# A change to a kernel

A Trainium2 kernel in Tile. Each change is traced through the code before it is run; then its result is given, and at the end why.

## The inputs

From the reference program:

~~~python
D_MODEL = 1024
BATCH = 1
SEQ = 1024
DEPTH = 2
CHUNK = 64
N_MIXERS = 2
EPS = 1e-6
RET_HEADS = 4
RET_QK_DIM = D_MODEL // RET_HEADS
RET_V_DIM = 2 * D_MODEL // RET_HEADS
RET_QK_WIDTH = RET_HEADS * RET_QK_DIM
RET_WIDTH = RET_HEADS * RET_V_DIM
ROPE_BASE = 10000.0
ATT_HEADS = 16
ATT_HEAD_DIM = 2 * D_MODEL // ATT_HEADS
ATT_WIDTH = ATT_HEADS * ATT_HEAD_DIM
LEFT_CHUNKS = 8
BAND = (LEFT_CHUNKS + 1) * CHUNK
MAX_REL = 2 * CHUNK
N_RET_LAYERS = (DEPTH + 1) // 2
N_ATT_LAYERS = DEPTH // 2
DEPTH_2 = 1
POOL_WINDOWS = (2, 4, 8, 16)
POOL_WIDTH = D_MODEL // 2
POOL_GROUP = POOL_WIDTH // len(POOL_WINDOWS)
N_HEADS = 8
QK_NOPE = 64
QK_ROPE = 32
QK_HEAD = QK_NOPE + QK_ROPE
V_HEAD = 64
ATTN_WIDTH = N_HEADS * V_HEAD
Q_LORA = D_MODEL // 4
KV_LORA = D_MODEL // 8
MIX_WIDTH = POOL_WIDTH + ATTN_WIDTH
IN_SPLITS = (POOL_WIDTH, POOL_WIDTH, Q_LORA, KV_LORA, QK_ROPE, ATTN_WIDTH)
IN_WIDTH = sum(IN_SPLITS)
ROPE_THETA = 10000.0
Q_BLOCK = 128
def setup_inputs(seed=0):
    out = dict(first_inputs(seed))
    for name, value in second_inputs(seed + 1).items():
        if name != "x":
            out[name + "_2"] = value
    return out
def setup_inputs(seed=0):
    import zlib
    import numpy as np
    out = dict(_drawn_inputs(seed))
    spreads = {}
    factors = {'att_q_g': 8.0,
     'att_k_g': 8.0,
     'att_rel_bias': 2.772,
     'ada_b_2': 6.256,
     'norm_g_2': 6.959,
     'pool_scale_2': 8.0,
     'g_q_lat_2': 8.0,
     'w_uq_2': 5.587,
     'g_kv_lat_2': 8.0,
     'g_qnorm_2': 8.0,
     'g_knorm_2': 8.0}
    for name, (base, spread) in spreads.items():
        noise = np.random.default_rng([zlib.crc32(name.encode()), seed]).standard_normal(out[name].shape)
        drawn = base * np.exp(spread * noise) if base else spread * noise
        out[name] = __import__('jax').numpy.asarray(drawn.astype(out[name].dtype))
    for name, factor in factors.items():
        out[name] = (out[name] * factor).astype(out[name].dtype)
    return out
~~~

## The kernel

This version passes the check below. Parts that the changes do not touch are left out, as marked.

~~~python
import math
from contextlib import ExitStack
import numpy as np
import concourse.bass as bass
import concourse.tile as tile
from concourse import mybir
from concourse.masks import make_identity
from concourse._compat import with_exitstack
F32 = mybir.dt.float32
F32R = mybir.dt.float32r
I32 = mybir.dt.int32
AF = mybir.ActivationFunctionType
ALU = mybir.AluOpType
AX = mybir.AxisListType
DRAM = bass.MemoryType.DRAM
PSUM = bass.MemoryType.PSUM
P = 128
S = 1024
D = 1024
NT = S // P
KB = D // P
EPS = 1e-6
BIG = 1e30
TWO_PI = 2.0 * math.pi
MAGIC = 12582912.0
_INS = ["x", "c", "positions", "norm_g", "ada_w", "ada_b", "ret_w_in", "ret_gn_g", "ret_w_out", "att_w_in",
# ... lines 27 to 29 left out
def _split_const(v, bits, n):
    parts = []
    for _ in range(n - 1):
        e = math.floor(math.log2(abs(v)))
        q = 2.0 ** (e - bits + 1)
        part = math.floor(v / q) * q
        parts.append(part)
        v -= part
    parts.append(float(np.float32(v)))
    return parts
PI_PARTS = _split_const(TWO_PI, 8, 4)
def _shape_consts():
    gam = 1.0 - 2.0 ** (-5.0 - np.arange(4, dtype=np.float64))
    j = np.arange(P)[:, None]
    i = np.arange(P)[None, :]
    dec = np.zeros((4, P, 3, P), np.float32)
    for h in range(4):
# ... lines 47 to 54 left out
    edge = np.ones((4, 16), np.float32)
    for gi, w in enumerate((2, 4, 8, 16)):
        for t in range(8):
            lo, hi = max(t - w // 2, 0), t + (w - w // 2)
            edge[gi, t] = w / (hi - lo)
            tt = S - 8 + t
            lo, hi = tt - w // 2, min(tt + (w - w // 2), S)
            edge[gi, 8 + t] = w / (hi - lo)
    return {"k_dec": dec, "k_inv0": inv0, "k_inv2": inv2, "k_edge": edge.reshape(1, 64)}
_CONSTS = _shape_consts()
GAMMA = [1.0 - 2.0 ** (-5.0 - h) for h in range(4)]
@with_exitstack
def trio_kernel(ctx: ExitStack, tc: tile.TileContext, a: dict, out: bass.AP):
    nc = tc.nc
    uid = [0]
    def nm(s):
        uid[0] += 1
        return f"{s}_{uid[0]}"
    hp = ctx.enter_context(tc.tile_pool(name="hp", bufs=16))
    gp = ctx.enter_context(tc.tile_pool(name="gp", bufs=1))
    pst = {}
    dp = ctx.enter_context(tc.tile_pool(name="dp", bufs=1, space=DRAM))
    PS_MAIN = {"pj": 3, "ot": 1, "b1": 2, "b2": 1}
    PS_ATT = {"ot": 1, "b1": 3, "b2": 2}
    def open_psum(cfg):
        g = tc.tile_pool(name=nm("ps"), bufs=1, space=PSUM, reuse_waits="tile")
        pst["guard"], pst["ps"], pst["cfg"] = g, g.__enter__(), cfg
    def close_psum():
        pst["guard"].__exit__(None, None, None)
    def bank(tag="pj"):
        return pst["ps"].tile([P, 512], F32, tag=tag, name=nm(tag), bufs=pst["cfg"][tag])
    def bank2():
        return pst["ps"].tile([P, 2, 512], F32, tag="b2", name=nm("b2"), bufs=pst["cfg"]["b2"])
    open_psum(PS_MAIN)
    def f5(cols=512):
        return gp.tile([P, 512], F32, tag="f5", name=nm("f5"), bufs=6)[:, :cols]
    def col(n, name):
        return gp.tile([P, n], F32, tag=name, name=nm(name))
    def small(n, tag="sml"):
        return gp.tile([P, n], F32, tag=tag, name=nm(tag), bufs=8)
    ident = gp.tile([P, P], F32, tag="ident", name="ident")
    make_identity(nc, ident)
    ones = gp.tile([P, P], F32, tag="ones", name="ones")
# ... lines 98 to 102 left out
    def tt(eng, o, i0, i1, op):
        eng.tensor_tensor(o, i0, i1, op=op)
    def sub_lo(eng, lo, src, hi):
        return eng.tensor_tensor(lo, src, hi.bitcast(F32), op=ALU.subtract)
    def rows_to_cols(dst, dram_rows, n, raw=False):
        r = gp.tile([32, P], F32, tag="rows", name=nm("rows"), bufs=2)
        nc.sync.dma_start(r[:n], dram_rows)
        ps = bank("b1")
        nc.tensor.transpose(ps[:, :n], r[:n, :], ident[:n, :n])
        nc.vector.tensor_copy(dst, ps[:, :n])
    def rstd_of(dst, ssq, inv_n, n):
        t = small(8)
        nc.gpsimd.tensor_scalar(t[:, :n], ssq, inv_n, EPS, op0=ALU.mult, op1=ALU.add)
        nc.gpsimd.tensor_tensor(dst, t[:, :n], nhalf[:, :n], op=ALU.pow)
    def stage(shape):
        return gp.tile(shape, F32, tag="wst", name=nm("wst"), bufs=2)
    def w_tile(shape):
        return (gp.tile(shape, F32R, tag="whi", name=nm("whi"), bufs=4),
                gp.tile(shape, F32R, tag="wlo", name=nm("wlo"), bufs=4))
    def split_w(st, shape, eng=None):
        hi, lo = w_tile(shape)
        nc.scalar.copy(hi, st)
        sub_lo(eng or nc.gpsimd, lo, st, hi)
        return hi, lo
    def load_w(src):
        for k0 in range(0, KB, 4):
            st = stage([P, 4, 256])
            dst = st if len(src.shape) == 3 else st.rearrange("p k (s n) -> p k s n", s=2)
            if len(src.shape) == 3:
                nc.sync.dma_start(dst, src[:, k0:k0 + 4])
            else:
                for s_ in range(2):
                    nc.sync.dma_start(dst[:, :, s_], src[:, k0:k0 + 4, s_])
            for k1 in range(0, 4, 2):
                yield k0 + k1, split_w(st[:, k1:k1 + 2, :], [P, 2, 256])
    def wcols(w, c0):
        return w.rearrange("(k p) n -> p k n", p=P)[:, :, c0:c0 + 256]
    def drain(g):
        for _ in g:
            pass
    def merge(ga, ta, gb, tb, rest=False):
        done_a = done_b = 0.0
        while True:
            first = done_a / ta <= done_b / tb
            c = next(ga if first else gb, None)
            if c is None:
                if not rest:
                    drain(gb if first else ga)
                return
            if first:
                done_a += c
            else:
                done_b += c
    def chain(*gens):
        for g in gens:
            yield from g
    def proj_t(hT, src, done):
        bg_slot()
        wt = list(load_w(src))
        for half in range(2):
            tk = slice(half * 512, half * 512 + 512)
            ps = [bank() for _ in range(2)]
            for k0, (hi, lo) in wt:
                for cb in range(2):
                    cs = slice(cb * P, cb * P + P)
                    for k in (k0, k0 + 1):
                        hh, hl = hT[k]
                        nc.tensor.matmul(ps[cb], hi[:, k - k0, cs], hh[:, tk], start=(k == 0), stop=False)
                        nc.tensor.matmul(ps[cb], hi[:, k - k0, cs], hl[:, tk], start=False, stop=False)
                        nc.tensor.matmul(ps[cb], lo[:, k - k0, cs], hh[:, tk], start=False, stop=(k == KB - 1))
                        yield 0.65
            done(half, ps)
    def proj_n(hT, src, done):
        bg_slot()
        wt = list(load_w(src))
        for th in range(2):
            ps = [bank().rearrange("p (t c) -> p t c", t=2) for _ in range(2)]
            for k0, (hi, lo) in wt:
                for t4 in range(4):
                    t = 4 * th + t4
                    tk = slice(t * P, t * P + P)
                    o = ps[t4 // 2][:, t4 % 2, :]
                    for k in (k0, k0 + 1):
                        hh, hl = hT[k]
                        nc.tensor.matmul(o, hh[:, tk], hi[:, k - k0, :], start=(k == 0 and t % 2 == 0), stop=False)
                        nc.tensor.matmul(o, hh[:, tk], lo[:, k - k0, :], start=False, stop=False)
                        nc.tensor.matmul(o, hl[:, tk], hi[:, k - k0, :], start=False,
                                         stop=(k == KB - 1 and t % 2 == 1))
                    yield 0.65
                    if k0 == KB - 2 and t % 2 == 1:
                        done(2 * th + t4 // 2, ps[t4 // 2])
    def silu_cols(c_ap, name):
        cc = col(8, name)
        rows_to_cols(cc, c_ap.rearrange("o (k p) -> (o k) p", p=P), 8)
        th = small(8)
        nc.scalar.activation(th, cc, AF.Tanh, scale=0.5)
        cs = col(8, name + "s")
        nc.vector.scalar_tensor_tensor(cs, th, 1.0, cc, op0=ALU.add, op1=ALU.mult)
        nc.vector.tensor_scalar(cs, cs, 0.5, None, op0=ALU.mult)
        return cs
    def ada_chunk(cs, w, b, c0, alloc=None, eng=None):
        acc = gp.tile([P, 512], F32, tag="acc", name=nm("acc"), bufs=2)
        src = w.rearrange("(k p) n -> p k n", p=P)
        for k2 in range(4):
            st = alloc() if alloc else gp.tile([P, 2, 512], F32, tag="ast", name=nm("ast"), bufs=1)
            (eng or nc.sync).dma_start(st, src[:, 2 * k2:2 * k2 + 2, c0:c0 + 512])
            for i in range(2):
                k = 2 * k2 + i
                if k == 0:
                    nc.vector.tensor_scalar(acc, st[:, 0, :], cs[:, 0:1], None, op0=ALU.mult)
                else:
                    nc.vector.scalar_tensor_tensor(acc, st[:, i, :], cs[:, k:k + 1], acc, op0=ALU.mult, op1=ALU.add)
        br = (alloc() if alloc else gp.tile([P, 2, 512], F32, tag="ast", name=nm("ast"), bufs=1))[0:1, 0, :]
# ... lines 216 to 218 left out
    def ada_cols(acc):
        ps = bank("b1")
        for i in range(4):
            nc.tensor.matmul(ps[:, i:i + 1], acc[:, i * P:i * P + P], ones[:, 0:1], start=True, stop=True)
        return ps
    mods = {}
    def ada_prep(l, c_ap, g_ap):
        mods[l] = dict(cs=silu_cols(c_ap, f"c{l}"), A=col(8, f"A{l}"), B=col(8, f"B{l}"), ng=col(8, f"ng{l}"))
        rows_to_cols(mods[l]["ng"], g_ap.rearrange("o (k p) -> (o k) p", p=P), 8)
    def ada_col_steps(l, w, b, alloc=None, eng=None):
        m = mods[l]
        for c in range(2):
            sl = slice(4 * c, 4 * c + 4)
            acc = ada_chunk(m["cs"], w, b, 1024 + 512 * c, alloc, eng)
            yield
            ps = ada_cols(acc)
            nc.vector.scalar_tensor_tensor(m["A"][:, sl], ps[:, :4], 1.0, m["ng"][:, sl], op0=ALU.add, op1=ALU.mult)
            acc = ada_chunk(m["cs"], w, b, 512 * c, alloc, eng)
            yield
            ps = ada_cols(acc)
            nc.vector.tensor_copy(m["B"][:, sl], ps[:, :4])
    def ada_gate_steps(l, w, b, gscale=1.0):
        g = gp.tile([P, D], F32, tag="gate", name=nm("gate"))
        mods[l]["gate"] = g
        for c in range(2):
            acc = ada_chunk(mods[l]["cs"], w, b, 2048 + 512 * c)
            yield
            ps = bank("b1")
            nc.tensor.matmul(ps, ones, acc, start=True, stop=True)
            nc.scalar.activation(g[:, 512 * c:512 * c + 512], ps, AF.Copy, scale=gscale)
    bg = []
    bg_n = [0]
    def bg_slot():
        bg_n[0] += 1
        if bg_n[0] % 3 == 0:
            while bg:
                try:
                    next(bg[0])
                    break
                except StopIteration:
                    bg.pop(0)
    def bg_flush():
        while bg:
            for _ in bg.pop(0):
                pass
    def alloc_hT():
        return [(hp.tile([P, S], F32R, tag="h", name=nm("hh")), hp.tile([P, S], F32R, tag="h", name=nm("hl")))
                for _ in range(KB)]
    def norm_pair(pool, l, hT, xts, tp):
# ... lines 268 to 270 left out
        for i, xt in enumerate(xts):
            xn = pool.tile([P, D], F32, tag="xn", name=nm("xn"), bufs=2)
# ... lines 273 to 279 left out
        for k2 in range(KB // 2):
# ... lines 281 to 285 left out
            for kk in range(2):
                k = 2 * k2 + kk
                tmp = f5(256)
                A, B = m["A"][:, k:k + 1], m["B"][:, k:k + 1]
                nc.vector.tensor_scalar(tmp, ps[:, kk, :], A, B, op0=ALU.mult, op1=ALU.add)
                nc.scalar.copy(hT[k][0][:, tk], tmp)
                sub_lo(nc.gpsimd, hT[k][1][:, tk], tmp, hT[k][0][:, tk])
    def load_wout(src, nk, c, colscale, alloc, wt, eng=None):
        cs = slice(512 * c, 512 * c + 512)
        for kp in range(nk // 2):
            st = stage([P, 2, 512])
            nc.sync.dma_start(st, src[:, 2 * kp:2 * kp + 2, cs])
            for i in range(2):
                k = 2 * kp + i
                hi, lo = alloc(k)
                if colscale is None:
                    nc.scalar.copy(hi, st[:, i, :])
                    sub_lo(eng or nc.vector, lo, st[:, i, :], hi)
                else:
                    sc = colscale[:, k:k + 1]
                    nc.scalar.activation(hi, st[:, i, :], AF.Copy, scale=sc)
                    nc.vector.scalar_tensor_tensor(lo, st[:, i, :], sc, hi.bitcast(F32),
                                                   op0=ALU.mult, op1=ALU.subtract)
                wt.append((hi, lo))
            yield 1.0
    def hp_page(k):
        t = hp.tile([P, 2, 512], F32R, tag="h", name=nm("wo"))
        return t[:, 0, :], t[:, 1, :]
    def out_rows(nk, wt, ys, ytile, t, done):
        ps = bank()
        for k4 in range(nk // 4):
# ... lines 317 to 326 left out
        done(t, ps)
    def out_first(l, w_out, nk, ys, x_src, x_dst, colscale, env):
        wt = []
        drain(load_wout(w_out.rearrange("(k p) n -> p k n", p=P), nk, 0, colscale, hp_page, wt))
        def done(t, ps):
            rows = slice(t * P, t * P + P)
            tmp = f5()
            nc.vector.tensor_tensor(tmp, ps, mods[l]["gate"][:, 0:512], op=ALU.mult)
            xo = f5()
            nc.sync.dma_start(xo, x_src[rows, 0:512])
            nc.vector.tensor_tensor(xo, xo, tmp, op=ALU.add)
            nc.scalar.dma_start(x_dst[rows, 0:512], xo)
        for t in range(NT):
            yield from out_rows(nk, wt, ys, lambda: env["yt"](), t, done)
    def out_second(l, w_out, nk, ys, x_src, x_dst, colscale, nxt, first, env):
        cs = slice(512, 1024)
        with tc.tile_pool(name=nm("po"), bufs=1, reuse_waits="tile") as po:
            def alloc(k):
                if k < 4:
                    return w_tile([P, 512])
                t = po.tile([P, 2, 512], F32R, tag="ow", name=nm("ow"), bufs=12)
                return t[:, 0, :], t[:, 1, :]
            env["yt"] = lambda: po.tile([P, 2, 4, P], F32R, tag="yt", name=nm("yt"), bufs=6)
# ... lines 350 to 354 left out
            def done(t, ps):
                rows = slice(t * P, t * P + P)
                tmp = f5()
                nc.vector.tensor_tensor(tmp, ps, mods[l]["gate"][:, cs], op=ALU.mult)
# ... lines 359 to 364 left out
                xt = po.tile([P, D], F32, tag="xt", name=nm("xt"), bufs=2)
# ... lines 366 to 375 left out
    def trig(ang, cos, sin, k):
        for _ in range(2):
            nc.vector.tensor_scalar(k, ang, 1.0 / TWO_PI, MAGIC, op0=ALU.mult, op1=ALU.add)
            nc.vector.tensor_scalar(k, k, -MAGIC, None, op0=ALU.add)
            for c in PI_PARTS:
                nc.vector.scalar_tensor_tensor(ang, k, -c, ang, op0=ALU.mult, op1=ALU.add)
        nc.vector.tensor_scalar(ang, ang, 3.1415925, -3.1415925, op0=ALU.min, op1=ALU.max)
        nc.scalar.activation(sin, ang, AF.Sin)
        nc.scalar.activation(k, ang, AF.Abs)
        nc.scalar.activation(cos, k, AF.Sin, scale=-1.0, bias=halfpi[:, 0:1])
    x0 = a["x"][0]
    xs = [dp.tile([S, D], F32, name=f"xs{i}") for i in range(2)]
    ys = [[dp.tile([P, 2, nk, P], F32, name=f"ys{l}_{t}") for t in range(NT)] for l, nk in enumerate((16, 16, 8))]
    ada_prep(0, a["c"], a["norm_g"][0:1])
    cos2 = gp.tile([P, NT, 16], F32, tag="cos2", name="cos2")
    sin2 = gp.tile([P, NT, 16], F32, tag="sin2", name="sin2")
    hT = alloc_hT()
    with tc.tile_pool(name="l0", bufs=1, reuse_waits="tile") as lp:
        cosT = lp.tile([P, S], F32, tag="cs", name="cosT", bufs=2)
        sinT = lp.tile([P, S], F32, tag="cs", name="sinT", bufs=2)
        sg_st = [dp.tile([S, 512], F32, name=f"sg0_{h}") for h in range(4)]
        def qk_tile(dt=F32R):
            return lp.tile([P, S], dt, tag="qk", name=nm("qk"), bufs=8)
# ... lines 399 to 404 left out
        ab = lp.tile([P, 16], F32, tag="ab", name="ab")
        rows_to_cols(ab, a["ada_b"][0:1, 0:2048].rearrange("o (k p) -> (o k) p", p=P), 16)
        nc.vector.tensor_scalar(ab[:, 8:16], ab[:, 8:16], 1.0, None, op0=ALU.add)
        def ada_part(c):
            sl = slice(4 * c, 4 * c + 4)
            for c0 in (1024, 0):
                acc = gp.tile([P, 512], F32, tag="acc", name=nm("acc"), bufs=2)
                src = a["ada_w"][0].rearrange("(k p) n -> p k n", p=P)
                c0 += 512 * c
                for k2 in range(4):
                    st = lp.tile([P, 2, 512], F32, tag="v", name=nm("ada0"), bufs=8)
# ... lines 416 to 419 left out
                            nc.vector.tensor_scalar(acc, st[:, 0, :], m["cs"][:, 0:1], None, op0=ALU.mult)
                        else:
                            nc.vector.scalar_tensor_tensor(acc, st[:, i, :], m["cs"][:, k:k + 1], acc,
                                                           op0=ALU.mult, op1=ALU.add)
# ... lines 424 to 446 left out
        def turn_x(k, q4, ps):
            for i in range(4):
                nc.tensor.transpose(ps[:, i * P:i * P + P], x_tiles[4 * q4 + i][:, k * P:k * P + P], ident)
            tmp = f5()
            A, B = m["A"][:, k:k + 1], m["B"][:, k:k + 1]
            if q4 and k >= 4:
                nc.vector.tensor_scalar(tmp, ps, A, B, op0=ALU.mult, op1=ALU.add)
            else:
                nc.scalar.activation(tmp, ps, AF.Identity, scale=A, bias=B)
            tk = slice(512 * q4, 512 * q4 + 512)
            nc.scalar.copy(hT[k][0][:, tk], tmp)
            return sub_lo(nc.vector if q4 or k % 2 else nc.gpsimd, hT[k][1][:, tk], tmp, hT[k][0][:, tk])
# ... lines 459 to 465 left out
        def gate_proj(h):
            for c in range(2):
                def done(tp, ps, c=c):
                    th = f5().rearrange("p (t c) -> p t c", t=2)
                    nc.scalar.activation(th, ps, AF.Tanh, scale=0.5)
                    nc.vector.scalar_tensor_tensor(th, th, 1.0, ps, op0=ALU.add, op1=ALU.mult)
                    nc.sync.dma_start(
                        sg_st[h][256 * tp:256 * tp + 256, 256 * c:256 * c + 256].rearrange("(t p) c -> p t c", p=P), th)
                yield from proj_n(hT, wcols(w, 4096 + 512 * h + 256 * c), done)
        def qkv_proj(h, res):
# ... lines 476 to 492 left out
            vt = [(lp.tile([P, 2, 512], F32R, tag="v", name=nm("vh"), bufs=8),
                   lp.tile([P, 2, 512], F32R, tag="v", name=nm("vl"), bufs=8)) for _ in range(4)]
            for c in range(2):
                cs = slice(256 * c, 256 * c + 256)
                def done(tp, ps, cs=cs):
                    nc.scalar.copy(vt[tp][0][:, :, cs], ps)
                    sub_lo(nc.vector, vt[tp][1][:, :, cs], ps, vt[tp][0][:, :, cs])
                yield from proj_n(hT, wcols(w, 2048 + 512 * h + 256 * c), done)
            res.append(vt)
        def retention(h, res):
            dec = lp.tile([P, 3, P], F32, tag="dec", name=nm("dec"))
            nc.sync.dma_start(dec, a["k_dec"][h])
            (q1, q2), (kk1, kk2), vt = res
            def score(p, j):
                qs = slice(256 * p, 256 * p + 256)
                js = slice(P * j, P * j + P)
                ps = bank("b1")[:, :256]
                for b, (kt, qt) in enumerate(((kk1, q1), (kk2, q2))):
                    nc.tensor.matmul(ps, kt[0][:, js], qt[0][:, qs], start=(b == 0), stop=False)
                    nc.tensor.matmul(ps, kt[0][:, js], qt[1][:, qs], start=False, stop=False)
                    nc.tensor.matmul(ps, kt[1][:, js], qt[0][:, qs], start=False, stop=(b == 1))
                i0 = 1 if j == 2 * p + 1 else 0
                cs = slice(P * i0, 256)
                st = f5(256)
                d0 = 2 * p + i0 - j
                f = 1.0 if d0 < 2 else GAMMA[h] ** (P * (d0 - 1))
                d1 = min(d0, 1)
                nc.vector.scalar_tensor_tensor(st[:, cs], ps[:, cs], f,
                                               dec[:, d1:d1 + 2 - i0, :].rearrange("p a b -> p (a b)"),
                                               op0=ALU.mult, op1=ALU.mult)
                sT = lp.tile([P, 2, 256], F32R, tag="sT", name=nm("sT"), bufs=4)
                nc.scalar.copy(sT[:, 0, cs], st[:, cs])
                sub_lo(nc.gpsimd, sT[:, 1, cs], st[:, cs], sT[:, 0, cs])
                return sT, i0
            def value(p, j, sT, i0, o):
                vh, vl = vt[j // 2]
                for i in range(i0, 2):
                    isl = slice(P * i, P * i + P)
                    last = j == 2 * p + i
                    nc.tensor.matmul(o[:, i, :], sT[:, 0, isl], vh[:, j % 2, :], start=(j == 0), stop=False)
                    nc.tensor.matmul(o[:, i, :], sT[:, 0, isl], vl[:, j % 2, :], start=False, stop=False)
                    nc.tensor.matmul(o[:, i, :], sT[:, 1, isl], vh[:, j % 2, :], start=False, stop=last)
# ... lines 535 to 549 left out
            def store(t, sg):
                ps = bank("ot")
                for b in range(4):
                    nc.tensor.transpose(ps[:, b * P:b * P + P], sg[:, b * P:b * P + P], ident)
                yo = lp.tile([P, 2, 512], F32R, tag="yo", name=nm("yo"), bufs=1)
                nc.scalar.copy(yo[:, 0, :], ps)
                sub_lo(nc.vector, yo[:, 1, :], ps, yo[:, 0, :])
                (nc.scalar if h == 3 else nc.sync).dma_start(
                    ys[0][t][:, :, 4 * h:4 * h + 4, :],
                    yo.bitcast(F32).rearrange("p a (k c) -> p a k c", k=4))
# ... lines 560 to 582 left out
        def gate_done(h, c):
            def done(tp, ps):
                th = f5().rearrange("p (t c) -> p t c", t=2)
                nc.scalar.activation(th, ps, AF.Tanh, scale=0.5)
                nc.vector.scalar_tensor_tensor(th, th, 1.0, ps, op0=ALU.add, op1=ALU.mult)
                nc.sync.dma_start(
                    sg_st[h][256 * tp:256 * tp + 256, 256 * c:256 * c + 256].rearrange("(t p) c -> p t c", p=P), th)
            return done
# ... lines 591 to 621 left out
        posi = lp.tile([P, S], I32, tag="v", name="posi", bufs=8)
        nc.sync.dma_start(posi, a["positions"].partition_broadcast(P))
        ang = lp.tile([P, S], F32, tag="v", name="ang", bufs=8)
        kk = lp.tile([P, S], F32, tag="v", name="kk", bufs=8)
# ... lines 626 to 628 left out
        pi2 = lp.tile([8, P], I32, tag="pi2", name="pi2")
        nc.sync.dma_start(pi2, a["positions_2"].rearrange("o (t p) -> (o t) p", p=P))
        pf2 = lp.tile([8, P], F32, tag="pf2", name="pf2")
        nc.vector.tensor_copy(pf2, pi2)
        ps = bank("b1")
# ... lines 634 to 649 left out
        for h in range(4):
# ... lines 651 to 655 left out
            else:
                bg_flush()
                env = {"left": 50.0, "yt": lambda: lp.tile([P, 2, 4, P], F32R, tag="cs", name=nm("yt"), bufs=2)}
# ... lines 659 to 667 left out
    rbd = dp.tile([16, P, 768], F32, name="rbd")
    rb1 = dp.tile([16, 768], F32, name="rb1")
    with tc.tile_pool(name="l1", bufs=1, reuse_waits="tile") as lp:
        rt = lp.tile([16, 768], F32, tag="s", name="rt", bufs=4)
        rr = lp.tile([16, 257], F32, tag="s", name="rr", bufs=4)
# ... lines 673 to 679 left out
        rows = gp.tile([32, P], F32, tag="rows", name=nm("rows"), bufs=2)
        nc.sync.dma_start(rows[0:1], a["att_q_g"])
        nc.sync.dma_start(rows[1:2], a["att_k_g"])
        ps = bank("b1")
# ... lines 684 to 691 left out
        def head_proj(h, res):
            hc = slice(h * P, h * P + P)
            tl = [(lp.tile([P, S], F32R, tag="qk", name=nm("qk"), bufs=8),
                   lp.tile([P, S], F32R, tag="qk", name=nm("qk"), bufs=8)) for _ in range(2)]
# ... lines 696 to 726 left out
            vh = lp.tile([P, NT, P], F32R, tag="v", name=nm("vh"), bufs=4)
            vl = lp.tile([P, NT, P], F32R, tag="v", name=nm("vl"), bufs=4)
            sgt = lp.tile([P, S], F32, tag="sg", name=nm("sg"), bufs=2)
            def done_vg(half, pvg):
                tk = slice(512 * half, 512 * half + 512)
                vf = f5()
                nc.scalar.copy(vf, pvg[0])
                th = f5()
                nc.scalar.activation(th, pvg[1], AF.Tanh, scale=0.5)
                nc.vector.scalar_tensor_tensor(sgt[:, tk], th, 1.0, pvg[1], op0=ALU.add, op1=ALU.mult)
                todo.append(lambda: trans_v(half, vf))
            def trans_v(half, vf):
                pt = bank("b1")
                for i in range(4):
                    nc.tensor.transpose(pt[:, i * P:i * P + P], vf[:, i * P:i * P + P], ident)
                vsl = slice(4 * half, 4 * half + 4)
                p4 = pt.rearrange("p (t c) -> p t c", t=4)
                nc.scalar.copy(vh[:, vsl, :], p4)
                sub_lo(nc.vector, vl[:, vsl, :], p4, vh[:, vsl, :])
# ... lines 746 to 760 left out
        def attention(h, res):
            (tl, (vh, vl), sgt) = res
            nb = lp.tile([P, 640], F32, tag="nb", name=nm("nb"), bufs=2)
# ... lines 764 to 769 left out
            def score(t):
                j0 = max(0, t - 4)
                n_k = (t + 1 - j0) * P
                ts_ = slice(t * P, t * P + P)
                sp = bank2()
                parts = [(0, n_k)] if n_k <= 512 else [(0, 320), (320, 640)]
                for i, (c0, c1) in enumerate(parts):
                    ksl = slice(j0 * P + c0, j0 * P + c1)
                    dst = sp[:, i, :c1 - c0]
                    nc.tensor.matmul(dst, qh[:, ts_], kh[:, ksl], start=True, stop=False)
                    nc.tensor.matmul(dst, qh[:, ts_], kl[:, ksl], start=False, stop=False)
                    nc.tensor.matmul(dst, ql[:, ts_], kh[:, ksl], start=False, stop=True)
                st = lp.tile([P, 640], F32, tag="s", name=nm("s"), bufs=4)
                mx = small(1, "m1")
                np_ = len(parts)
                w_ = n_k // np_
                nc.vector.tensor_tensor_reduce(
                    out=st[:, :n_k].rearrange("p (a b) -> p a b", a=np_), in0=sp[:, :np_, :w_],
                    in1=nb[:, 640 - n_k:].rearrange("p (a b) -> p a b", a=np_), scale=1.0, scalar=3e38,
                    op0=ALU.add, op1=ALU.min, accum_out=mx[:, 0:1])
                sm = small(1, "m2")
                nc.scalar.activation(st[:, :n_k], st[:, :n_k], AF.Exp, scale=-1.0, bias=mx[:, 0:1],
                                     accum_out=sm[:, 0:1])
                rv = small(1, "m3")
                nc.vector.reciprocal(rv, sm)
                nc.gpsimd.tensor_scalar(st[:, :n_k], st[:, :n_k], rv[:, 0:1], 1.0, op0=ALU.mult, op1=ALU.mult)
                probs[t] = (st, j0)
            def keys(p):
                return list(range(max(0, 2 * p - 4), 2 * p + 2))
            def turn(p, g):
# ... lines 800 to 809 left out
                pT = lp.tile([P, 2, 2, 256], F32R, tag="pT", name=nm("pT"), bufs=3)
# ... lines 811 to 814 left out
            def value(p, g):
# ... lines 816 to 825 left out
                if 2 * g + 2 == len(js):
                    yf = f5(256)
                    nc.vector.tensor_tensor(yf, ot, sgt[:, 256 * p:256 * p + 256], op=ALU.mult)
                    yo = lp.tile([P, 2, 256], F32R, tag="yo", name=nm("yo"), bufs=2)
# ... lines 830 to 847 left out
        for h in range(16):
# ... lines 849 to 857 left out
            else:
                bg_flush()
                env = {"left": 60.0, "yt": lambda: lp.tile([P, 2, 4, P], F32R, tag="qk", name=nm("yt"), bufs=8)}
# ... lines 861 to 868 left out
    sg2d = dp.tile([512, S], F32, name="sg2d")
    with tc.tile_pool(name="l2", bufs=1, reuse_waits="tile") as lp:
        glat = col(3, "glat")
        rows = gp.tile([32, P], F32, tag="rows", name=nm("rows"), bufs=2)
        nc.sync.dma_start(rows[0:2], a["g_q_lat_2"].rearrange("o (k p) -> (o k) p", p=P))
        nc.sync.dma_start(rows[2:3], a["g_kv_lat_2"])
        ps = bank("b1")
# ... lines 876 to 879 left out
        gqk = gp.tile([P, 2, 96], F32, tag="gqk", name="gqk")
        nc.sync.dma_start(gqk[:, 0, :], a["g_qnorm_2"].partition_broadcast(P))
        nc.sync.dma_start(gqk[:, 1, :], a["g_knorm_2"].partition_broadcast(P))
        edge = gp.tile([P, 64], F32, tag="edge", name="edge")
# ... lines 884 to 886 left out
        grow = gp.tile([2, 96], F32, tag="grow", name="grow")
        nc.sync.dma_start(grow[0:1], a["g_qnorm_2"])
        nc.sync.dma_start(grow[1:2], a["g_knorm_2"])
        ps = bank("b1")
# ... lines 891 to 896 left out
        def gain_tab(name, tab, which, c0):
            g_ = lp.tile([P, NT, 16], F32, tag=name, name=name)
            nc.vector.tensor_tensor(g_, tab, gqk[:, which, c0:c0 + 16].unsqueeze(1).to_broadcast([P, NT, 16]),
                                    op=ALU.mult)
            return g_
        qc1, qs2 = gain_tab("qc1", cos2, 0, 64), gain_tab("qs2", sin2, 0, 80)
        qs1, qc2 = gain_tab("qs1", sin2, 0, 64), gain_tab("qc2", cos2, 0, 80)
        latT = [(lp.tile([P, S], F32R, tag="lat", name=nm("lat"), bufs=6),
                 lp.tile([P, S], F32R, tag="lat", name=nm("lat"), bufs=6)) for _ in range(3)]
        kr = lp.tile([P, NT, 32], F32, tag="kr", name="kr")
        kss = lp.tile([P, NT], F32, tag="kss", name="kss")
        for part, c0 in enumerate((1024, 1280)):
            def done(tp, ps, part=part):
# ... lines 910 to 921 left out
                for i in range(2):
                    nc.vector.tensor_scalar(ln[:, i, :wd], ps[:, i, :wd], rs[:, i:i + 1], None, op0=ALU.mult)
                if part == 1:
                    nc.vector.tensor_copy(kr[:, 2 * tp:2 * tp + 2, :], ps[:, :, 128:160])
                pt = bank("b1").rearrange("p (b t c) -> p b t c", b=2, t=2)
                for b in range(wd // P):
                    for i in range(2):
                        nc.tensor.transpose(pt[:, b, i, :], ln[:, i, b * P:b * P + P], ident)
                for b in range(wd // P):
                    hi, lo = latT[2 * part + b]
                    sc = glat[:, 2 * part + b:2 * part + b + 1]
                    src = pt[:, b].rearrange("p t c -> p (t c)")
                    nc.scalar.activation(hi[:, tk], src, AF.Copy, scale=sc)
                    nc.vector.scalar_tensor_tensor(lo[:, tk], src, sc, hi[:, tk].bitcast(F32),
                                                   op0=ALU.mult, op1=ALU.subtract)
            drain(proj_n(hT, wcols(w, c0), done))
        nc.vector.tensor_tensor(kr, kr, gqk[:, 1, 64:96].unsqueeze(1).to_broadcast([P, NT, 32]), op=ALU.mult)
        krr = lp.tile([P, NT, 32], F32, tag="krr", name="krr")
        ra = f5(128).rearrange("p (t c) -> p t c", t=NT)
        nc.vector.tensor_tensor(krr[:, :, 0:16], kr[:, :, 0:16], cos2, op=ALU.mult)
        nc.vector.tensor_tensor(ra, kr[:, :, 16:32], sin2, op=ALU.mult)
        nc.vector.tensor_tensor(krr[:, :, 0:16], krr[:, :, 0:16], ra, op=ALU.subtract)
        nc.vector.tensor_tensor(krr[:, :, 16:32], kr[:, :, 16:32], cos2, op=ALU.mult)
        rb = f5(128).rearrange("p (t c) -> p t c", t=NT)
        nc.vector.tensor_tensor(rb, kr[:, :, 0:16], sin2, op=ALU.mult)
        nc.vector.tensor_tensor(krr[:, :, 16:32], krr[:, :, 16:32], rb, op=ALU.add)
        wuq = a["w_uq_2"][0].rearrange("(k p) n -> p k n", p=P)
        wukv = a["w_ukv_2"][0]
        def second_stage(g):
            st = stage([P, 2, 384])
            nc.sync.dma_start(st, wuq[:, :, 384 * g:384 * g + 384])
            qwh, qwl = [lp.tile([P, 2, 384], F32R, tag="s", name=nm("qw"), bufs=4) for _ in range(2)]
# ... lines 954 to 957 left out
            kw = lp.tile([P, 2, 512], F32R, tag="v", name=nm("kw"), bufs=2)
# ... lines 959 to 962 left out
            def turn(t, src, which):
                tk = slice(t * P, t * P + P)
                pt = bank("b1").rearrange("p (h c) -> p h c", h=4)
                for hh in range(4):
                    nc.tensor.transpose(pt[:96, hh, :], src[:, hh, :], ident)
                o = lp.tile([96, 2, 4, P], F32R, tag="t2", name=nm("t2"), bufs=3)
# ... lines 969 to 976 left out
            for t in range(NT):
# ... lines 978 to 985 left out
                lh, ll = latT[2]
                nc.tensor.matmul(pk, lh[:, tk], kwh, start=True, stop=False)
                nc.tensor.matmul(pk, lh[:, tk], kwl, start=False, stop=False)
                nc.tensor.matmul(pk, ll[:, tk], kwh, start=False, stop=True)
                yield 1.6
                qkv = lp.tile([P, 896], F32, tag="qkv", name=nm("qkv"), bufs=2)
# ... lines 992 to 1001 left out
                nc.vector.tensor_reduce(ssq[:, 4:8], kn[:, :, 0:64], axis=AX.X, op=ALU.add)
                nc.vector.tensor_scalar(ssq[:, 4:8], ssq[:, 4:8], kss[:, t:t + 1], None, op0=ALU.add)
                rs = small(8)
                rstd_of(rs, ssq, 1.0 / 96, 8)
# ... lines 1006 to 1020 left out
                v_ = lp.tile([P, 4, 2, 64], F32R, tag="vst", name=nm("vst"), bufs=2)
# ... lines 1022 to 1031 left out
        qk2 = [[dp.tile([96, 2, 4, S], F32, name=f"qk2_{g}_{i}") for i in range(2)] for g in range(2)]
        v2 = [dp.tile([P, NT, 4, 2, 64], F32, name=f"v2_{g}") for g in range(2)]
        def gate_attn(c):
            def done(half, pg):
                for cb in range(2):
                    ps = pg[cb]
                    th = f5()
                    nc.scalar.activation(th, ps, AF.Tanh, scale=0.5)
                    nc.vector.scalar_tensor_tensor(th, th, 1.0, ps, op0=ALU.add, op1=ALU.mult)
                    r0 = 256 * c + 128 * cb
                    nc.sync.dma_start(sg2d[r0:r0 + P, 512 * half:512 * half + 512], th)
            yield from proj_t(hT, wcols(w, 1440 + 256 * c), done)
        merge(chain(gate_attn(0), gate_attn(1)), 41.5, chain(second_stage(0), second_stage(1)), 40.0)
        for c in range(2):
            pooled = []
            n_ = S + 16
            us = [lp.tile([P, n_], F32, tag="s", name=nm("u"), bufs=4) for _ in range(2)]
            for u in us:
                nc.gpsimd.memset(u[:, 0:8], 0.0)
                nc.gpsimd.memset(u[:, S + 8:n_], 0.0)
            def done(half, pu, us=us):
                for cb in range(2):
                    nc.scalar.copy(us[cb][:, 8 + 512 * half:8 + 512 * half + 512], pu[cb])
            drain(proj_t(hT, wcols(w, 256 * c), done))
            for cb in range(2):
                gi = 2 * c + cb
                win = (2, 4, 8, 16)[gi]
                u = us[cb]
                cur = lp.tile([P, n_], F32, tag="s", name=nm("u"), bufs=4)
                nc.gpsimd.tensor_tensor(cur[:, 1:n_], u[:, 0:n_ - 1], u[:, 1:n_], op=ALU.add)
                lo_, hi_ = 1, n_
                sh = 1
                while 2 * sh < win:
                    nxt_ = lp.tile([P, n_], F32, tag="s", name=nm("u"), bufs=4)
# ... lines 1066 to 1076 left out
                pw = lp.tile([P, 2, P], F32R, tag="pw", name=nm("pw"), bufs=2)
                nc.scalar.copy(pw[:, 0, :], pwf)
                sub_lo(nc.gpsimd, pw[:, 1, :], pwf, pw[:, 0, :])
                pr = lp.tile([P, S], F32, tag="v", name=nm("pr"), bufs=2)
                for half in range(2):
                    tk = slice(512 * half, 512 * half + 512)
                    dT = lp.tile([P, 2, 512], F32R, tag="pT", name=nm("dT"), bufs=3)
                    nc.scalar.copy(dT[:, 0, :], m_[:, tk])
                    sub_lo(nc.gpsimd, dT[:, 1, :], m_[:, tk], dT[:, 0, :])
                    po_ = bank("b1")
                    nc.tensor.matmul(po_, pw[:, 0, :], dT[:, 0, :], start=True, stop=False)
                    nc.tensor.matmul(po_, pw[:, 0, :], dT[:, 1, :], start=False, stop=False)
                    nc.tensor.matmul(po_, pw[:, 1, :], dT[:, 0, :], start=False, stop=True)
                    nc.vector.tensor_scalar(pr[:, tk], po_, psc[:, gi:gi + 1], None, op0=ALU.mult)
                pooled.append(pr)
            def done(half, pg, c=c, pooled=pooled):
                tk = slice(512 * half, 512 * half + 512)
                for cb in range(2):
# ... lines 1095 to 1100 left out
                    yo = lp.tile([P, 2, 512], F32R, tag="pT", name=nm("yo"), bufs=3)
                    nc.scalar.copy(yo[:, 0, :], th)
                    sub_lo(nc.gpsimd, yo[:, 1, :], th, yo[:, 0, :])
                    for i in range(4):
                        nc.sync.dma_start(ys[2][4 * half + i][:, :, gi, :], yo[:, :, P * i:P * i + P].bitcast(F32))
            drain(proj_t(hT, wcols(w, 512 + 256 * c), done))
        bg_flush()
        close_psum()
        open_psum(PS_ATT)
        def load_head(h):
            g, hh = divmod(h, 4)
            qk = []
            for which in range(2):
                for i in range(2):
                    if h == 0:
                        pg = lp.tile([96, S], F32R, tag="lat", name=nm("qk2"), bufs=6)
                    else:
                        pg = hp.tile([96, S], F32R, tag="h", name=nm("qk2"))
                    nc.sync.dma_start(pg.bitcast(F32), qk2[g][which][:, i, hh, :])
                    qk.append(pg)
            vv = lp.tile([P, NT, 2, 64], F32R, tag="lat", name=nm("v2"), bufs=6)
            nc.sync.dma_start(vv.bitcast(F32), v2[g][:, :, hh])
            sg = lp.tile([64, S], F32, tag="t2", name=nm("sg"), bufs=3)
            nc.sync.dma_start(sg, sg2d[64 * h:64 * h + 64, :])
            return qk, vv, sg
        heads, probs, acc_o, turned = {}, {}, {}, {}
        def score(n, i):
            h, p = divmod(n, 4)
            if h >= 8:
                return
            if h == 0 and h not in heads:
                heads[h] = load_head(h)
            (qh, ql, kh, kl), _, _ = heads[h]
            isl = slice(256 * p + P * i, 256 * p + P * i + P)
            sp = bank2()
            for kq in range(2):
                ks = slice(512 * kq, 512 * kq + 512)
                nc.tensor.matmul(sp[:, kq, :], qh[:, isl], kh[:, ks], start=True, stop=False)
                nc.tensor.matmul(sp[:, kq, :], qh[:, isl], kl[:, ks], start=False, stop=False)
                nc.tensor.matmul(sp[:, kq, :], ql[:, isl], kh[:, ks], start=False, stop=True)
            mx = small(1, "m1")
            spf = sp.rearrange("p a b -> p (a b)")
            nc.vector.tensor_reduce(mx, spf, axis=AX.X, op=ALU.min)
            sx = lp.tile([P, S], F32, tag="s", name=nm("s"), bufs=4)
            sm = small(1, "m2")
            nc.scalar.activation(sx, spf, AF.Exp, scale=-1.0, bias=mx[:, 0:1], accum_out=sm[:, 0:1])
            rv = small(1, "m3")
            nc.vector.reciprocal(rv, sm)
            nc.gpsimd.tensor_scalar(sx, sx, rv[:, 0:1], 1.0, op0=ALU.mult, op1=ALU.mult)
            probs[n, i] = sx
        def turn(n, j2):
            pp = bank("b1").rearrange("p (j t c) -> p j t c", j=2, t=2)
            for u in range(2):
                j = 2 * j2 + u
                for i in range(2):
                    nc.tensor.transpose(pp[:, u, i, :], probs[n, i][:, j * P:j * P + P], ident)
            pT = lp.tile([P, 2, 2, 256], F32R, tag="pT", name=nm("pT"), bufs=3)
            ppf = pp.rearrange("p j t c -> p j (t c)")
            nc.scalar.copy(pT[:, 0], ppf)
            sub_lo(nc.vector, pT[:, 1], ppf, pT[:, 0])
            turned[n, j2] = pT
        def value(n, j2):
            h, p = divmod(n, 4)
            _, vv, sg = heads[h]
            if j2 == 0:
                acc_o[n] = bank("ot")[:, :256]
            ot, pT = acc_o[n], turned.pop((n, j2))
            for u in range(2):
                j = 2 * j2 + u
# ... lines 1170 to 1181 left out
            nc.vector.tensor_tensor(yf[:64], ot[:64], ob[:64], op=ALU.add)
            nc.gpsimd.tensor_tensor(yf[:64], yf[:64], sg[:, 256 * p:256 * p + 256], op=ALU.mult)
            yo = lp.tile([64, 2, 256], F32R, tag="vst", name=nm("yo2"), bufs=2)
            nc.scalar.copy(yo[:, 0, :], yf[:64])
            sub_lo(nc.gpsimd, yo[:, 1, :], yf[:64], yo[:, 0, :])
            r0 = 64 * (h % 2)
            for i in range(2):
                nc.sync.dma_start(ys[2][2 * p + i][r0:r0 + 64, :, 4 + h // 2, :],
                                    yo[:, :, P * i:P * i + P].bitcast(F32))
        def attention2(n0, n1):
            for n in range(n0, n1):
                if n % 4 == 1 and n < 28:
                    heads[n // 4 + 1] = load_head(n // 4 + 1)
                score(n + 1, 0)
                turn(n, 0)
                yield 1.75
                if n > n0:
                    value(n - 1, 3)
                turn(n, 1)
                value(n, 0)
                yield 1.5
                score(n + 1, 1)
                turn(n, 2)
                value(n, 1)
                turn(n, 3)
                yield 2.7
                value(n, 2)
                yield 0.5
            value(n1 - 1, 3)
            yield 0.5
        wo = [[], []]
        wo_src = a["w_out_2"][0].rearrange("(k p) n -> p k n", p=P)
        def lat_page(k):
            if k < 4:
                return hp_page(k)
            t = lp.tile([P, 2, 512], F32R, tag="lat", name=nm("wo"), bufs=6)
            return t[:, 0, :], t[:, 1, :]
        def after(prev, fn):
            if prev is None:
                return fn()
            with tc.issue_after(getattr(prev, "ins", prev)):
                return fn()
        def final_rows():
            ld = [None]
            def chained(dst, src):
                ld[0] = after(ld[0], lambda: nc.sync.dma_start(dst, src))
            def loads(t):
                y, xo = [], []
                for k4 in range(2):
                    y.append(lp.tile([P, 2, 4, P], F32R, tag=("v", "t2")[k4], name=nm("yt"), bufs=(2, 3)[k4]))
                    chained(y[-1].bitcast(F32), ys[2][t][:, :, 4 * k4:4 * k4 + 4, :])
                for c in range(2):
                    xo.append(f5())
                    chained(xo[-1], xs[1][t * P:t * P + P, 512 * c:512 * c + 512])
                return y, xo
            nxt = loads(0)
            for t in range(NT):
                y, xo = nxt
                if t + 1 < NT:
                    nxt = loads(t + 1)
                for c in range(2):
                    cs = slice(512 * c, 512 * c + 512)
                    ps = bank()
                    for k in range(8):
                        hi, lo = wo[c][k]
                        y_, i = y[k // 4], k % 4
                        nc.tensor.matmul(ps, y_[:, 0, i, :], hi, start=(k == 0), stop=False)
                        nc.tensor.matmul(ps, y_[:, 0, i, :], lo, start=False, stop=False)
                        nc.tensor.matmul(ps, y_[:, 1, i, :], hi, start=False, stop=(k == 7))
                        if k % 2:
                            yield 1.3
                    tmp = f5()
                    nc.vector.tensor_tensor(tmp, ps, mods[2]["gate"][:, cs], op=ALU.mult)
                    nc.vector.tensor_tensor(xo[c], xo[c], tmp, op=ALU.add)
                    chained(out[0][t * P:t * P + P, cs], xo[c])
        score(0, 0)
        score(0, 1)
        drain(attention2(0, 8))
        att = attention2(8, 28)
        merge(att, 100.0, load_wout(wo_src, 8, 0, None, hp_page, wo[0], nc.gpsimd), 4.0)
        close_psum()
        open_psum({"pj": 3, "ot": 1, "b1": 2, "b2": 1})
        att = attention2(28, 32)
        merge(att, 8.0, load_wout(wo_src, 8, 1, None, lat_page, wo[1], nc.gpsimd), 4.0, rest=True)
        rows = final_rows()
        merge(att, 14.0, rows, 14.0)
    close_psum()
def kernel(**inputs):
    import numpy as _np
    import concourse.bacc as _bacc
    import concourse.tile as _tile
    from concourse import mybir as _mybir
    from concourse.bass_utils import run_bass_kernel_spmd as _run
    nc = _bacc.Bacc("TRN2", target_bir_lowering=False, num_devices=1)
    host = {}
    for name in _INS:
        arr = _np.ascontiguousarray(inputs[name])
        if name == "att_rel_bias":
            name, arr = "k_rrev", _np.ascontiguousarray(arr[0][:, ::-1])
        host[name] = arr
    host.update(_CONSTS)
    arrays, args = {}, {}
    for name, arr in host.items():
        arrays[f"in_{name}_dram"] = arr
        args[name] = nc.dram_tensor(f"in_{name}_dram", arr.shape, _mybir.dt.from_np(arr.dtype),
                                    kind="ExternalInput").ap()
    out = nc.dram_tensor("out_0_dram", (1, S, D), _mybir.dt.float32, kind="ExternalOutput").ap()
    with _tile.TileContext(nc, schedule_with_timeline_sim=True) as tc:
        trio_kernel(tc, args, out)
    r = _run(nc, [arrays], core_ids=[0])
    return r.results[0]["out_0_dram"]
~~~

## The check

Each version is built for the chip and then run in the instruction-level simulator with its race detector on. The run must end, and the outputs must be finite and agree with the reference within bounds. A version can fail by a data race, a semaphore race, a deadlock, NaN or inf, wrong values, a read of memory that it has not written, or a refusal by the build. The simulator fills memory that was never written with NaN and refuses most reads of bytes that still belong to an earlier tile. Tile gives a tile its slot at its first write; tiles of one tag take their slots in the order in which the code first writes them, while other ready work may be reordered; a deadlock over slots is found when the kernel is built.

## Change 1, to the kernel above

~~~diff
--- before.py
+++ after.py
@@ -1,3 +1,4 @@
+import itertools
 import math
 from contextlib import ExitStack
 import numpy as np
@@ -1212,7 +1213,7 @@
         wo = [[], []]
         wo_src = a["w_out_2"][0].rearrange("(k p) n -> p k n", p=P)
         def lat_page(k):
-            if k < 4:
+            if k >= 4:
                 return hp_page(k)
             t = lp.tile([P, 2, 512], F32R, tag="lat", name=nm("wo"), bufs=6)
             return t[:, 0, :], t[:, 1, :]
@@ -1229,42 +1230,45 @@
                 y, xo = [], []
                 for k4 in range(2):
                     y.append(lp.tile([P, 2, 4, P], F32R, tag=("v", "t2")[k4], name=nm("yt"), bufs=(2, 3)[k4]))
-                    chained(y[-1].bitcast(F32), ys[2][t][:, :, 4 * k4:4 * k4 + 4, :])
+                chained(y[0].bitcast(F32), ys[2][t][:, :, 0:4, :])
+                chained(y[1][:, :, 0:3, :].bitcast(F32), ys[2][t][:, :, 4:7, :])
                 for c in range(2):
                     xo.append(f5())
                     chained(xo[-1], xs[1][t * P:t * P + P, 512 * c:512 * c + 512])
+                chained(y[1][:, :, 3:4, :].bitcast(F32), ys[2][t][:, :, 7:8, :])
                 return y, xo
             nxt = loads(0)
             for t in range(NT):
                 y, xo = nxt
                 if t + 1 < NT:
                     nxt = loads(t + 1)
-                for c in range(2):
-                    cs = slice(512 * c, 512 * c + 512)
-                    ps = bank()
-                    for k in range(8):
-                        hi, lo = wo[c][k]
-                        y_, i = y[k // 4], k % 4
-                        nc.tensor.matmul(ps, y_[:, 0, i, :], hi, start=(k == 0), stop=False)
-                        nc.tensor.matmul(ps, y_[:, 0, i, :], lo, start=False, stop=False)
-                        nc.tensor.matmul(ps, y_[:, 1, i, :], hi, start=False, stop=(k == 7))
-                        if k % 2:
-                            yield 1.3
-                    tmp = f5()
-                    nc.vector.tensor_tensor(tmp, ps, mods[2]["gate"][:, cs], op=ALU.mult)
-                    nc.vector.tensor_tensor(xo[c], xo[c], tmp, op=ALU.add)
-                    chained(out[0][t * P:t * P + P, cs], xo[c])
+                banks = [bank() for _ in range(2)]
+                order = [(c, k) for c in range(2) for k in range(7)] + [(0, 7), (1, 7)]
+                if t == NT - 1:
+                    order = [(c, k) for c in range(2) for k in range(8)]
+                for n_, (c, k) in enumerate(order):
+                    hi, lo = wo[c][k]
+                    y_, i, ps = y[k // 4], k % 4, banks[c]
+                    nc.tensor.matmul(ps, y_[:, 0, i, :], hi, start=(k == 0), stop=False)
+                    nc.tensor.matmul(ps, y_[:, 0, i, :], lo, start=False, stop=False)
+                    nc.tensor.matmul(ps, y_[:, 1, i, :], hi, start=False, stop=(k == 7))
+                    if k == 7:
+                        cs = slice(512 * c, 512 * c + 512)
+                        tmp = f5()
+                        nc.vector.tensor_tensor(tmp, ps, mods[2]["gate"][:, cs], op=ALU.mult)
+                        nc.vector.tensor_tensor(xo[c], xo[c], tmp, op=ALU.add)
+                        chained(out[0][t * P:t * P + P, cs], xo[c])
+                    yield 0.65
         score(0, 0)
         score(0, 1)
         drain(attention2(0, 8))
         att = attention2(8, 28)
-        merge(att, 100.0, load_wout(wo_src, 8, 0, None, hp_page, wo[0], nc.gpsimd), 4.0)
+        w1 = load_wout(wo_src, 8, 1, None, lat_page, wo[1], nc.gpsimd)
+        merge(att, 100.0, chain(load_wout(wo_src, 8, 0, None, hp_page, wo[0], nc.gpsimd), itertools.islice(w1, 2)), 6.0)
         close_psum()
         open_psum({"pj": 3, "ot": 1, "b1": 2, "b2": 1})
-        att = attention2(28, 32)
-        merge(att, 8.0, load_wout(wo_src, 8, 1, None, lat_page, wo[1], nc.gpsimd), 4.0, rest=True)
-        rows = final_rows()
-        merge(att, 14.0, rows, 14.0)
+        drain(w1)
+        merge(attention2(28, 32), 24.0, final_rows(), 24.0)
     close_psum()
 def kernel(**inputs):
     import numpy as _np
~~~

### Trace

1. The diff, hunk by hunk.
- `import itertools` is added at file level.
- `lat_page`: `if k < 4` becomes `if k >= 4`. k 0..3 now use tag "lat" (6 slots); k 4..7 use tag "h" (16 slots).
- `loads(t)`: y[1] (tag "t2") is filled by two DMAs, blocks 4..6 of `ys[2][t]`, then block 7 after the two `xs[1]` loads.
- Row loop: two "pj" banks are taken up front and the (c, k) order puts k=7 last, except for t=7.
- Schedule: two steps of `w1` join the first merge, the rest drains after the PSUM pool change, and `attention2(28, 32)` is merged with `final_rows()` from their starts at 24.0 / 24.0.

2. Does `itertools.islice(w1, 2)` lose a step? `load_wout` runs one kp body per yield. The islice takes kp=0 and kp=1, appending k=0..3, and stops without a third advance. `chain` uses `yield from g`, which accepts an islice and leaves `w1` open. `drain(w1)` then appends k=4..7. `wo[1]` has eight entries in order.

3. Lat slots. In the first merge one trip of `attention2` yields 1.75+1.5+2.7+0.5 = 6.45. The w1 steps are the fifth and sixth of b, run when done_a exceeds 66.7 and 83.3. 66.7 falls in n=18. n=20 starts at 77.4, and after its third yield the sum is 83.35, so kp=1 is emitted there. Live lat tiles then: vv of head 5, the first two weight pages and two new ones; vv of head 4 has had its last reader, `value(19, 3)`, emitted earlier in n=20. Head 6's vv at n=21 brings the count to 6. Head 7's vv at n=25 follows `value(23, 3)` of n=24, the last reader of head 5's vv. The peak is 4+2 = 6, and each needed slot is freed by instructions written earlier.

4. Tag "h": wo[0] holds 8 pages, and two heads hold 4 each, so 16 at n=25..26. `drain(w1)` asks for 4 more after `attention2(8, 28)`. Head 6's q and k are last read by `score(27, 1)` at n=26, so 4 pages can come free, leaving 8 + 4 (head 7) + 4 = 16. It fits.

5. PSUM across the pool change. Before `close_psum()` the merge ends with `drain(ga)`, since rest is False, so `value(27, 3)` and `score(28, 0/1)` are emitted. What crosses is `probs[28, i]`, an SBUF tile of tag "s". The new pool is 3+1+2+2 = 8 banks. The two row accumulations sit in separate "pj" tiles, so their interleaved starts do not clear each other's bits: the Trainium skill's PSUM page confines that clear to one 2 KiB bank and the written quadrants. With t=1, the second `bank()` needs a third-plus-one slot, available once t=0's c=0 bank is read by its `tensor_tensor`. No cycle there.

6. Does each accumulation still have one start and one stop? For t=0 the order is (0,0)..(0,6), (1,0)..(1,6), (0,7), (1,7). Each c starts at k=0 and stops at k=7. For t=7 it is c=0 k 0..7, then c=1. All 16 pairs occur once, and `xo[c]` is stored after its k=7. Correct arithmetic, given correct operands.

7. Tile tags in the early start: y[1] and `sg` share "t2" with 3 slots: head 7's sg, y[1] of t=0 and of t=1 give 3. Head 6's sg is last read in `value(27, 3)`. "v" holds two y[0] tiles in 2 slots. f5 has 4 xo plus short-lived tiles out of 6. Part of `value` is left out, so its exact f5 use is not counted here.

8. Who writes block 7 of `ys[2][t]`, and when, relative to the read? The writer is in `value`:
`nc.sync.dma_start(ys[2][2 * p + i][r0:r0 + 64, :, 4 + h // 2, :], ...)`.
Blocks 4, 5, 6 come from heads 0..5. Block 7 comes from head 6 (partitions 0..63) and head 7 (`r0 = 64 * (h % 2)`, partitions 64..127). Head 7 is n=28..31. n=28 (p=0) covers ys[2][0] and ys[2][1]. The finishing call for n=28 is `value(28, 3)`, made in trip 29 after its first yield.

9. Run the last merge by hand. done_a = done_b = 0, so att goes first: n=28 emits `score(29, 0)`, `turn(28, 0)`, yields 1.75. Now 1.75/24 <= 0 is false, so rows goes. Its first `next` runs `nxt = loads(0)` and, with t=0, `nxt = loads(1)`. Both emit
`chained(y[1][:, :, 3:4, :].bitcast(F32), ys[2][t][:, :, 7:8, :])`.
At this point n=28 has had no `value` call at all. `value(28, 3)` is only written once att has passed 1.75+1.5+2.7+0.5+1.75 = 8.2.

10. Could something delay the read until that store? Dependencies are drawn from the order in which the code writes the accesses. The read is recorded first, so the later store becomes a write after a read and waits for the load, not the reverse. `chained` adds only an order among the loads and output stores, through `issue_after` on the previous one. Placing block 7 last within `loads` moves it behind two xs loads, but not behind any attention step.

11. Were partitions 64..127 of block 7 written by anyone else? `done` in the pooling part writes `[:, :, gi, :]` with gi 0..3. Head 6 writes rows 0..63 of block 7. Nothing printed writes rows 64..127 other than head 7. In ys[2][0] and ys[2][1] those bytes are therefore unwritten when loaded.

12. The same count on the old code, to resolve why it held: its earlier merge advanced att to 8.2 and returned by `rest=True`. The next merge gave att the first turn, which emitted `value(28, 3)` before rows ran. That turn is gone.

13. A middle trip: `loads(2)` comes when t=1 begins, at done_b = 10.4. `value(29, 3)` is emitted only after att reaches 14.65, so ys[2][2] is also read early. `loads(3)` comes at 20.8, after that store. `loads(4)` comes at 31.2, past att's total of 26.3, so the later tiles are sound. The last trip, t=7, is sound as well.

14. Weighing. Steps 2 to 6 closed: slots, pages, banks and accumulation order. Step 9 does not close, and it holds on every schedule since it follows from emission order. The load for row tile 0 should take head 7's half of block 7 from DRAM bytes never written. Those bytes are NaN in the simulator, and the k=7 matmul would spread them over the row tile if the run continued. The forecast is a read of unwritten memory met first, with NaN as its possible outward form.

Verdict before the run: it reads memory that it has not written, or goes out of bounds (chance of passing: 4 in 100).

### Result

The version produced NaN or inf.

~~~text
NonfiniteError: ys2_0_95 has 16384 nan elements, 50%
~~~

## Trying a fix

Step 9 found it. The row loads are written before `value(28, 3)`; `ys2_0_95` is `ys[2][0]`, whose block 7 holds 128 * 2 * 128 = 32768 elements. The 16384 NaN (50%) are head 7's 64 partitions. Each block 7 load must be written after its store, as step 13 also requires for `ys[2][2]`.

~~~diff
--- before.py
+++ after.py
@@ -1236,5 +1236,4 @@
                     xo.append(f5())
                     chained(xo[-1], xs[1][t * P:t * P + P, 512 * c:512 * c + 512])
-                chained(y[1][:, :, 3:4, :].bitcast(F32), ys[2][t][:, :, 7:8, :])
                 return y, xo
             nxt = loads(0)
@@ -1250,4 +1249,6 @@
                     hi, lo = wo[c][k]
                     y_, i, ps = y[k // 4], k % 4, banks[c]
+                    if c == 0 and k == 7:
+                        chained(y[1][:, :, 3:4, :].bitcast(F32), ys[2][t][:, :, 7:8, :])
                     nc.tensor.matmul(ps, y_[:, 0, i, :], hi, start=(k == 0), stop=False)
                     nc.tensor.matmul(ps, y_[:, 0, i, :], lo, start=False, stop=False)
~~~

Row 0 reaches its block 7 load at done_b 9.1; rows run only with done_a above that, hence past 8.2, where `value(28, 3)` is written. Row 1 loads at 19.5, and row 2 at 29.9, after all 26.3 of attention. No tile or first-write order changes. The remaining risks are a slot cycle through the chained loads, which now wait on attention stores, or a race that the NaN hid; both look small, since the build accepted the same tiles. Chance of passing: 86 in 100.

The patched version passed the check.

The patched version passed, in the simulator and not on a chip. The patch cures the fault: each block 7 load is now written after head 7's store. It gives up fetching block 7 a row ahead, also for rows 3 to 7, whose loads were already late enough. The order rests on the yield counts and the 24.0 weights, with no test in the code. No other printed place needs mending.

## Why change 1 failed

The rule is Tile's: accesses to the same bytes are ordered as the code writes them, so a load written before a store of those bytes never waits for it, and `chained` orders only its own DMAs. Before the change, the merge at 8.0 left attention at 8.2, and the first attention turn of the next merge wrote `value(28, 3)`, with the store of head 7's first query block, before the rows began. On a chip, which was not tried, the early load would take whatever DRAM held, so the row tile would be wrong.

The trace in hindsight. The forecast was right in cause; the check showed it as NaN in the loaded DRAM tile, the outward form named in step 14.

Steps 8 and 9 decided it, with step 10 closing the escape.

Recounted and holding: 66.7, 83.35, 8.2, 10.4, 14.65, 20.8, 26.3, 31.2, and the 16 "h" pages. Step 13's early load of `ys[2][2]` is the same fault, and the patched version moves it to 29.9. Steps 7, 8 and 11 lean on `value`, partly left out. The pass supports steps 2 to 7 in the simulator only.

To carry over. When a change starts a consumer generator alongside its producer, count the yields up to the producer's last store of each block. A load written before that store reads old bytes, however late it stands in a chain of loads.
